# A change to a kernel

A Trainium2 kernel in raw Bass. Each change is traced through the code before it is run; then its result is given, and at the end why.

## The inputs

From the reference program:

~~~python
D_MODEL = 1024
BATCH = 1
SEQ = 256
DEPTH = 1
HEAD_DIM = D_MODEL // 16
N_FOX_HEADS = 8
N_MOBA_HEADS = 8
FOX_WIDTH = N_FOX_HEADS * HEAD_DIM
MOBA_WIDTH = N_MOBA_HEADS * HEAD_DIM
IN_COLS = 3 * FOX_WIDTH + N_FOX_HEADS + 3 * MOBA_WIDTH + 2 * D_MODEL
Q_BLOCK = 128
MOBA_BLOCK = 256
MOBA_TOPK = 3
MOBA_Q_CHUNK = 32
PEER_HEADS = 8
PEER_N_KEYS = 128
PEER_N_EXPERTS = PEER_N_KEYS * PEER_N_KEYS
PEER_TOPK = 16
PEER_QUERY_DIM = 256
PEER_HALF = PEER_QUERY_DIM // 2
PEER_TOKEN_CHUNK = 128
EPS = 1e-6
NEG = -1e30
kernel_name = "hybrid_fox_moba_peer_adaln_block"
_drawn_inputs = setup_inputs
def setup_inputs(seed: int = 0) -> dict:
    key = jax.random.key(seed)
    ks = jax.random.split(key, 20)
    D = D_MODEL
    nrm = lambda k, shape, s: jax.random.normal(k, shape, jnp.float32) * s
    return {
        "x": nrm(ks[0], (BATCH, SEQ, D), 1.0),
        "c": nrm(ks[1], (BATCH, D), 1.0),
        "w_ada": nrm(ks[2], (DEPTH, D, 6 * D), D ** -0.5),
        "b_ada": nrm(ks[3], (DEPTH, 6 * D), 0.02),
        "norm1_g": 1.0 + nrm(ks[4], (DEPTH, D), 0.05),
        "w_in": nrm(ks[5], (DEPTH, D, IN_COLS), D ** -0.5),
        "b_fgate": jnp.linspace(1.0, 4.0, N_FOX_HEADS, dtype=jnp.float32)[None, :] + nrm(ks[6], (DEPTH, N_FOX_HEADS), 0.1),
        "fox_q_g": 1.0 + nrm(ks[7], (DEPTH, HEAD_DIM), 0.05),
        "fox_k_g": 1.0 + nrm(ks[8], (DEPTH, HEAD_DIM), 0.05),
        "moba_q_g": 1.0 + nrm(ks[9], (DEPTH, HEAD_DIM), 0.05),
        "moba_k_g": 1.0 + nrm(ks[10], (DEPTH, HEAD_DIM), 0.05),
        "w_up_fox": nrm(ks[11], (DEPTH, FOX_WIDTH, D), FOX_WIDTH ** -0.5),
        "w_up_moba": nrm(ks[12], (DEPTH, MOBA_WIDTH, D), MOBA_WIDTH ** -0.5),
        "w_out": nrm(ks[13], (DEPTH, D, D), D ** -0.5),
        "norm2_g": 1.0 + nrm(ks[14], (DEPTH, D), 0.05),
        "w_peer_q": nrm(ks[15], (DEPTH, D, PEER_HEADS * PEER_QUERY_DIM), D ** -0.5),
        "peer_sub_keys": nrm(ks[16], (DEPTH, PEER_HEADS, 2, PEER_N_KEYS, PEER_HALF), PEER_HALF ** -0.5),
        "peer_u": nrm(ks[17], (DEPTH, PEER_N_EXPERTS, D), D ** -0.5),
        "peer_v": nrm(ks[18], (DEPTH, PEER_N_EXPERTS, D), (PEER_HEADS * PEER_TOPK) ** -0.5),
    }
def setup_inputs(seed=0):
    import zlib
    import numpy as np
    out = dict(_drawn_inputs(seed))
    spreads = {}
    factors = {'b_ada': 3.555,
     'norm1_g': 3.81,
     'fox_q_g': 8.0,
     'fox_k_g': 8.0,
     'moba_q_g': 8.0,
     'moba_k_g': 8.0,
     'norm2_g': 7.963}
    for name, (base, spread) in spreads.items():
        noise = np.random.default_rng([zlib.crc32(name.encode()), seed]).standard_normal(out[name].shape)
        drawn = base * np.exp(spread * noise) if base else spread * noise
        out[name] = jnp.asarray(drawn.astype(out[name].dtype))
    for name, factor in factors.items():
        out[name] = (out[name] * factor).astype(out[name].dtype)
    return out
~~~

## The kernel

This version passes the check below. Parts that the changes do not touch are left out, as marked.

~~~python
import math
from contextlib import ExitStack
import concourse.bass as bass
from concourse import mybir
F32 = mybir.dt.float32
F32R = mybir.dt.float32r
U32 = mybir.dt.uint32
I32 = mybir.dt.int32
ALU = mybir.AluOpType
ACT = mybir.ActivationFunctionType
AX_X = mybir.AxisListType.X
P = 128
EPS = 1e-6
NEG = -1e30
HD = 64
HEADS = 8
TOPK = 16
LISTS = 2 * HEADS
WIDE = 4
# ... lines 20 to 27 stand in the diff
QA, VA, KA, QB, KB, VB = range(6)
QK = (QA, KA, QB, KB)
NZ_QKV = 6
STEPS = HEADS + 3
NZ = 10
# ... lines 33 to 40 stand in the diff
ROWS = 2 * HEADS * TOPK
GROUPS = [[(0, 1), (1, 1), (2, 2), (4, 2), (6, 2)], [(0, 2), (2, 2), (4, 2), (6, 2)]]
SLOT = {
    "h2T1": 0,
    "queries": ((None, None, 1, 2, 7, 8, 14, 15), (4, 5, 10, 11, 17, 18, 24, 25)),
    "keys": ((None, 0, 4, 10, 18), (30, 38, 46, 54)),
    "pairs": ((None, 1, 6, 12, 20), (32, 40, 48, 56)),
# ... lines 48 to 54 stand in the diff
    for n in range(ROWS):
        while waiting and waiting[0][1] <= n:
            order.insert(0, waiting.pop(0)[0]) if n else order.append(waiting.pop(0)[0])
        name = order.pop(0)
        order.append(name)
        table.append((name, fills.get(name, 0), last.get(name)))
        fills[name] = fills.get(name, 0) + 1
        last[name] = n
# ... lines 63 to 69 left out
def z_order(tiles):
    items = []
    behind = []
# ... lines 73 to 86 stand in the diff
    items = [("xT", t, h) for t in range(tiles) for h in range(2)]
    items.append("ada_cols")
    items += [key for key in z_order(tiles) if key[0] != "qkT"]
# ... lines 90 to 121 left out
def block_kernel(nc, x, small, b_ada, b_fgate, ada_t, in_t, up_t, out_t, peer_t, keys_t, peer_uv, out):
    T, D = x.shape[1], x.shape[2]
    TILES = T // P
    KD = D // P
    HALF = D // 2
    NG = TILES * HEADS
    GW = HEADS * HD
    slopes = [2.0 ** (-8.0 * (h + 1) / HEADS) for h in range(HEADS)]
# ... lines 130 to 138 stand in the diff
    table = plan_buffers()
    with ExitStack() as ctx:
        def sb(name, shape, dt=F32):
            return ctx.enter_context(nc.sbuf_tensor(name, shape, dt))
        def sem(name):
            return ctx.enter_context(nc.semaphore(name))
        ring = sb("ring", [P, NW, KD, 512])
        qkT = sb("qkT", [P, 4, 4, T])
        v_sb = sb("v_sb", [P, TILES, 2, GW])
        with ExitStack() as first:
            def sb_first(name, shape):
                return first.enter_context(nc.sbuf_tensor(name, shape, F32R))
            hT_hi = sb_first("hT_hi", [P, KD, T])
            hT_lo = sb_first("hT_lo", [P, KD, T])
            w_hi = sb_first("w_hi", [P, NHI, 512])
            w_lo = sb_first("w_lo", [P, NLO, 512])
# ... lines 155 to 164 left out
        score = sb("score", [P, NS, T])
        pT = sb("pT", [P, 2, TILES, P])
        tmp = sb("tmp", [P, 2, 512])
        flat = score[:].rearrange("p a n -> p (a n)")
        qn = flat.rearrange("p (a n) -> p a n", n=512)
# ... lines 170 to 181 left out
        gain = sm[:, 72:76]
        wf = sm[:, 76:140].rearrange("p (k h) -> p k h", h=HEADS)
        group_no = {(t, n): n + t * len(GROUPS[0]) for t in range(TILES) for n in range(len(GROUPS[t]))}
        silu = sb("silu", [P, KD])
# ... lines 186 to 192 stand in the diff
        ones = sb("ones", [P, P])
        mask = sb("mask", [P, T])
        dist = sb("dist", [P, T])
        iota_i = sb("iota_i", [P, TOPK], I32)
        iota_f = sb("iota_f", [P, TOPK])
        ss = sb("ss", [P, TILES * HEADS])
        sq4 = sb("sq4", [P, 4])
        root_of_one = sb("root_of_one", [P, 1])
        nrm = sb("nrm", [P, 4, TILES * HEADS])
        mx = sb("mx", [P, 2, HEADS])
        rsum = sb("rsum", [P, 2, HEADS])
# ... lines 204 to 214 left out
        ps_y = ctx.enter_context(nc.psum_tensor("ps_y", [P, D], F32))
# ... lines 216 to 241 left out
        s_gate = sem("gate_product_ready")
        s_gz = sem("gate_logits_ready")
# ... lines 244 to 247 left out
        s_item = sem("psum_item_ready")
# ... lines 249 to 251 left out
        s_sq = sem("squares_ready")
# ... lines 253 to 257 left out
        s_fone = sem("one_plus_exp_ready")
        s_fln = sem("log_ready")
        s_F = sem("F_ready")
# ... lines 261 to 266 stand in the diff
        s_h_hi = sem("hT_hi_ready")
        s_h_lo = sem("hT_lo_ready")
        s_turned = sem("q_or_k_turned")
        s_turned_read = sem("q_or_k_in_sbuf")
        s_w_hi = sem("weights_hi_ready")
        s_w_lo = sem("weights_lo_ready")
        s_w_used = sem("weight_block_multiplied")
# ... lines 274 to 291 left out
        def bank(key):
            if key in turned_no:
                n = turned_no[key] % 2
                return ps_y[:, n * 512:(n + 1) * 512]
            return banks[plan[key] % NB]
        def await_item(eng, key):
            if key in turned_no:
                eng.wait_ge(s_turned, turned_no[key] + 1)
            else:
                eng.wait_ge(s_item, plan[key] + 1)
        def read(ins, key):
            return ins.then_inc(s_turned_read if key in turned_no else s_bank[plan[key] % NB], 1)
        def await_read(eng, key):
            if key in turned_no:
                eng.wait_ge(s_turned_read, turned_no[key] + 1)
            else:
                eng.wait_ge(s_bank[plan[key] % NB], plan[key] // NB + 1)
        def await_chunk_read(eng, n):
            what, m = chunks[n]
            if what == "ada" and m < ADA_FIRST:
                if m < ADA_FIRST - 1:
                    eng.wait_ge(s_summed, m + 1)
                else:
# ... lines 315 to 335 stand in the diff
                await_item(eng, {"0": ("o", 1, 1), "1": ("qp", 1, 5), "2": ("qp", 1, 3), "3": ("up", 1, 1, 1)}[name[1]])
        def gates_done(u):
            return [n // KD * TILES + t for n in gate_blocks(u) if n % KD == KD - 1 for t in range(TILES)]
        block = ctx.enter_context(nc.Block())
        @block.sync
        def _(sp):
            def chunk(n):
                what, m = chunks[n]
                if n >= NW:
                    await_chunk_read(sp, n - NW)
                dst = ring[:, n % NW, :, :]
                src = {"ada": ada_t, "z": in_t, "up": up_t, "out": out_t}[what][m]
                sp.dma_start(dst, src).then_inc(s_chunk[n % NW], 16)
            sp.dma_start(sm[:], small).then_inc(s_small, 16)
            chunk(0)
            sp.dma_start(x_sb[:], x[0].rearrange("(t p) d -> p t d", p=P)).then_inc(s_x, 16)
            for n in range(1, ADA_FIRST):
                chunk(n)
            sp.wait_ge(s_zero, 1)
            for r, at in enumerate((2, 4, 3, 5)):
# ... lines 356 to 362 stand in the diff
            await_item(sp, ("up", 1, 1, 0))
            sp.dma_start(peer_place[1], peer_t[1]).then_inc(s_peer[1], 16)
            await_item(sp, ("o", 1, 3))
            sp.dma_start(peer_place[2], peer_t[2]).then_inc(s_peer[2], 16)
            await_item(sp, ("qp", 1, 1))
            sp.dma_start(peer_place[3], peer_t[3]).then_inc(s_peer[3], 16)
            for t in range(TILES):
                for h in range(2):
                    cut = slice(h * HALF, (h + 1) * HALF)
                    sp.wait_ge(s_yrow, 2 * t + h + 1)
                    sp.dma_start(out[0, t * P:(t + 1) * P, cut], wide[:, cut]).then_inc(s_stored, 16)
            sp.wait_ge(s_stored, 32 * TILES)
        @block.gpsimd
        def _(pool):
# ... lines 377 to 379 left out
            pool.affine_select(out=ident[:], in_=ident[:], compare_op=ALU.not_equal, fill=1.0, base=0,
                               pattern=[[-1, P]], channel_multiplier=1).then_inc(s_const, 1)
            pool.memset(rows[:], 0.0).then_inc(s_zero, 1)
            pool.memset(mask[:], 0.0).then_inc(s_pool, 1)
            pool.memset(sel[:], 0.0).then_inc(s_pool, 1)
# ... lines 385 to 391 stand in the diff
            pool.tensor_copy(dist[:], dist_i).then_inc(s_pool, 1)
            pool.tensor_copy(iota_f[:], iota_i[:]).then_inc(s_const, 1)
            pool.wait_ge(s_pool, 7)
            pool.affine_select(out=dist[:], in_=dist[:], compare_op=ALU.is_ge, fill=-NEG, base=P,
                               pattern=[[-1, T]], channel_multiplier=1).then_inc(s_const, 1)
# ... lines 397 to 408 left out
        def _(dve):
            steps = [0]
            def link(ins):
                steps[0] += 1
                ins.then_inc(s_dve, 1)
                dve.wait_ge(s_dve, steps[0])
            roots = [0]
            def inverse_root(n, count):
                v, r, q, m = (nrm[:, j, 0:count] for j in range(4))
                roots[0] += 1
                dve.tensor_scalar(v, ss[:, 0:count], 1.0 / n, EPS, ALU.mult, ALU.add).then_inc(s_var, 1)
                dve.wait_ge(s_root, roots[0])
                link(dve.reciprocal(r, q))
                link(dve.tensor_tensor(m, r, r, ALU.mult))
                link(dve.tensor_tensor(m, m, v, ALU.mult))
                link(dve.tensor_scalar(m, m, -0.5, 1.5, ALU.mult, ALU.add))
                link(dve.tensor_tensor(v, r, m, ALU.mult))
            def partials(first, last):
                for j in range(first, last):
                    n, k = j // KD, j % KD
                    acc = sums[:, n % 2, :]
                    no = chunk_no["ada", n]
                    w = ring[:, no % NW, k, :]
                    if k == 0:
                        dve.wait_ge(s_chunk[no % NW], 16 * (no // NW + 1))
                        if n >= ADA_FIRST + 2:
                            await_item(dve, ("ada", n - 2))
                        r, h = (n - ADA_FIRST) // 2, n % 2
                        bias = rows[:, (0, 2, 1, 3)[r], h * HALF:(h + 1) * HALF]
                        link(dve.scalar_tensor_tensor(out=acc, in0=w, scalar=silu[:, 0:1], in1=bias,
                                                      op0=ALU.mult, op1=ALU.add))
                        continue
                    ins = dve.scalar_tensor_tensor(out=acc, in0=w, scalar=silu[:, k:k + 1], in1=acc,
                                                   op0=ALU.mult, op1=ALU.add)
                    if k < KD - 1:
                        link(ins)
# ... lines 445 to 456 stand in the diff
                acc = sums_first[:, n % 2, :]
                dve.wait_ge(s_chunk[n % NW], 16)
# ... lines 459 to 465 stand in the diff
                ins.then_inc(s_acc, 1)
            dve.wait_ge(s_small, 16)
            dve.wait_ge(s_sig, 1)
# ... lines 469 to 475 stand in the diff
                inverse_root(D, 1)
                if t:
                    await_item(dve, ("xT", t - 1, 1))
                dve.tensor_scalar(wide[:], x_sb[:, t, :], nrm[:, 0, 0:1], None, ALU.mult).then_inc(s_xn, 1)
                dve.wait_ge(s_xn, t + 1)
            for n in range(1, ADA_FIRST):
                partials_first(n)
            await_item(dve, "ada_cols")
# ... lines 484 to 486 left out
            await_read(dve, "ada_cols")
            dve.scalar_tensor_tensor(out=a1[:], in0=mod[:, 8:16], scalar=1.0, in1=cols[:, 8:16],
                                     op0=ALU.add, op1=ALU.mult).then_inc(s_a1, 1)
            dve.wait_ge(s_a1, 1)
            for k in range(KD):
# ... lines 492 to 494 left out
                if k % 4 == 3:
                    read(ins, key)
                else:
                    ins.then_inc(s_h, 1)
            def h_low():
                for n in range(KD // 2):
                    cut = slice(2 * n, 2 * n + 2)
# ... lines 502 to 508 stand in the diff
                read(dve.tensor_scalar(xs, bank("f")[0:HEADS, 0:T], bf[:, 0:1], None, ALU.add), "f")
                await_read(dve, "f")
                link(dve.scalar_tensor_tensor(out=a, in0=xs, scalar=-1.0, in1=xs, op0=ALU.mult, op1=ALU.min))
                dve.tensor_scalar(xs, xs, 0.0, None, ALU.min).then_inc(s_fneg, 1)
                dve.wait_ge(s_fneg, 1)
            def forget_gates():
                dve.wait_ge(s_fexp, 1)
                dve.tensor_scalar(b, b, 1.0, None, ALU.add).then_inc(s_fone, 1)
# ... lines 517 to 561 stand in the diff
                par = g
                for s in range(STEPS):
                    if s < HEADS:
                        key = ("S", t, g, s)
                        sl = score[:, s % NS, 0:nk]
                        await_item(dve, key)
                        if n0 + s >= NS:
                            o = n0 + s - NS
# ... lines 570 to 590 stand in the diff
                    await_read(dve, ("ada", n))
                for h in range(2):
                    key = ("g2", h)
                    await_item(dve, key)
                    cut = slice(h * HALF, (h + 1) * HALF)
                    read(dve.scalar_tensor_tensor(out=rows[:, 1, cut], in0=rows[:, 1, cut], scalar=1.0,
                                                  in1=bank(key)[:], op0=ALU.add, op1=ALU.mult), key)
                    await_read(dve, key)
            def up(t, c_):
                for g in range(2):
                    key = ("up", t, c_, g)
                    await_item(dve, key)
                    dve.wait_ge(s_sigmoid, 4 * t + 2 * c_ + g + 1)
                    read(dve.tensor_tensor(tmp[:, g, :], gates[:, t, 2 * g + c_, :], bank(key)[:], ALU.mult), key)
                    await_read(dve, key)
                if t:
                    await_item(dve, ("mixT", t - 1, c_))
                dve.tensor_tensor(wide[:, c_ * 512:(c_ + 1) * 512], tmp[:, 0, :], tmp[:, 1, :],
                                  ALU.add).then_inc(s_xn, 1)
# ... lines 610 to 664 left out
            def choose_experts(t, n):
                h, nh = GROUPS[t][n]
                nk = nh * TOPK
                tp = tv[:, 0:nh, :]
                at = t * P + h * TOPK
# ... lines 670 to 672 left out
                lo, hi, l2, h2_ = (pw[:, n, 0:nk] for n in range(4))
# ... lines 674 to 703 left out
            behind = {}
# ... lines 705 to 712 left out
            def dots(pair):
                for n in (2 * pair, 2 * pair + 1):
                    dve.wait_ge(s_uv[table[n][0]], 16 * (table[n][1] + 1))
                    at = n % (2 * TOPK)
# ... lines 717 to 754 left out
        def _(act):
            rooted = [0]
            def root(count):
                rooted[0] += 1
                act.wait_ge(s_var, rooted[0])
                act.activation(nrm[:, 2, 0:count], nrm[:, 0, 0:count], ACT.Sqrt).then_inc(s_root, 1)
            act.dma_start(bf[:], b_fgate.rearrange("a h -> h a")).then_inc(s_bf, 16)
            act.wait_ge(s_small, 16)
            act.activation(silu[:], cols[:, 0:KD], ACT.Sigmoid).then_inc(s_sig, 1)
            act.wait_ge(s_x, 16)
            for t in range(TILES):
                act.activation(tmp[:].rearrange("p a n -> p (a n)"), x_sb[:, t, :], ACT.Square,
                               accum_out=ss[:, 0:1]).then_inc(s_sq, 1)
# ... lines 768 to 777 left out
            def h_high():
                await_read(act, ("xT", 0, 1))
                await_read(act, ("xT", 1, 1))
                for n in range(KD // 2):
# ... lines 782 to 790 stand in the diff
                        await_block(act, j - NHI)
                    act.activation(w_hi[:, j % NHI, :], ring[:, no % NW, k, :], ACT.Copy).then_inc(s_w_hi, 1)
            def forget_logs():
                act.wait_ge(s_fneg, 1)
                act.activation(fx[:, 2, :], fx[:, 1, :], ACT.Exp).then_inc(s_fexp, 1)
                act.wait_ge(s_fone, 1)
                act.activation(fx[:, 1, :], fx[:, 2, :], ACT.Ln).then_inc(s_fln, 1)
            qk_items = [("z", a, b) for a in QK for b in range(TILES)]
            qk = 0
            behind = []
            def qk_out():
                c_, t = behind.pop(0)
                key = ("qkT", c_, t)
                await_item(act, key)
                place = QK.index(c_)
                ins = act.activation(qkT[:, place, :, t * P:(t + 1) * P],
                                     bank(key)[:].rearrange("p (a n) -> p a n", n=P), ACT.Copy,
                                     scale=gain[:, place:place + 1])
                read(ins, key)
            def row_out(n):
                key = ("ada", n)
                await_item(act, key)
# ... lines 813 to 820 stand in the diff
                    if c_ in QK:
                        if qk >= 2:
# ... lines 823 to 830 stand in the diff
                while behind and behind[0][0] < c_:
# ... lines 832 to 846 stand in the diff
                    act.wait_ge(s_gate, m + 1)
                    act.activation(gates[:, m % TILES, m // TILES, :], ps_y[:, (m % 2) * 512:(m % 2 + 1) * 512],
                                   ACT.Copy).then_inc(s_gz, 1)
            def sigmoids(t):
                act.wait_ge(s_gz, 4 * TILES)
# ... lines 852 to 855 left out
            def norm2_diagonals():
                for k in range(KD):
                    act.activation(diag[:, k, :], ident[:], ACT.Copy, scale=cols[:, 16 + k:17 + k]).then_inc(s_dg, 1)
            def attention(t, g):
                nk = (t + 1) * P
                n0 = (t * 2 + g) * HEADS
                for s in range(STEPS):
# ... lines 863 to 870 stand in the diff
                        await_item(act, key)
                        read(act.activation(pT[:, h % 2, 0:t + 1, :],
                                            bank(key)[:, 0:nk].rearrange("p (a n) -> p a n", n=P), ACT.Copy), key)
                    if 0 <= s - 3 < HEADS and (s - 3) % 2 == 1:
                        pair = (s - 3) // 2
                        key = ("y", t, g, pair)
                        await_item(act, key)
                        read(act.activation(yT[:, t, g, pair, :], bank(key)[:, 0:P], ACT.Copy), key)
                    between((2 * t + g) * STEPS + s)
            def to_tT(t, name, h):
                key = (name, t, h)
                await_item(act, key)
# ... lines 883 to 887 left out
            def queries(t, m):
                key = ("qp", t, m)
                await_item(act, key)
                read(act.activation(qp[:, m % 2, :, :],
                                    bank(key)[:, 0:2 * P].rearrange("p (a n) -> p a n", n=P), ACT.Copy), key)
                if scored(t, m):
                    key = ("sc", t, m)
                    first, width = scored(t, m)[0], 2 * P * len(scored(t, m))
# ... lines 896 to 905 left out
            def expert_weights(pair):
                first = 2 * pair
                at, two = first % (2 * TOPK), slice(first % TOPK, first % TOPK + 2)
# ... lines 909 to 911 left out
                for n in (first, first + 1):
                    c_ = n % TOPK
                    act.activation(ew[:, c_:c_ + 1], g_sb[:, n:n + 1], ACT.Copy,
                                   scale=gel[:, c_:c_ + 1]).then_inc(s_ew, 1)
                for n in (first, first + 1):
# ... lines 917 to 920 left out
                    act.activation(diag[:, n % ND, :], ident[:], ACT.Copy,
                                   scale=ew[:, c_:c_ + 1]).then_inc(s_diag, 1)
            behind = {}
# ... lines 924 to 956 left out
        def _(pe):
            def fill(key):
                n = plan[key]
                if n >= NB:
                    pe.wait_ge(s_bank[n % NB], n // NB)
                return banks[n % NB]
            def done(ins):
                return ins.then_inc(s_item, 1)
            def chunk(key):
                n = chunk_no[key]
                pe.wait_ge(s_chunk[n % NW], 16 * (n // NW + 1))
# ... lines 968 to 973 left out
            def ada_row(n):
                pe.wait_ge(s_acc, n + 1)
                done(pe.matmul(fill(("ada", n))[:], ones[:], sums[:, n % 2, :], start=True, stop=True))
            def ada_first(n):
                b = bank("ada_cols")
# ... lines 979 to 987 stand in the diff
                                    ones[:, 0:1], start=True, stop=True)
                if n < ADA_FIRST - 1:
                    ins.then_inc(s_summed, 1)
# ... lines 991 to 999 left out
            for n in range(1, ADA_FIRST):
                ada_first(n)
            def h_ready(t, k):
                if k % 4 == 3:
# ... lines 1004 to 1009 stand in the diff
                    for k in range(KD):
                        ins = pe.matmul(b[0:HEADS, 0:T], wf[:, k, :], hT[:, k, :], start=(k == 0), stop=(k == KD - 1))
                    done(ins)
                elif key == "Fcol":
                    pe.wait_ge(s_F, 1)
                    b = fill(key)
                    for t in range(TILES):
                        ins = pe.transpose(b[:, t * HEADS:(t + 1) * HEADS], fx[:, 1, t * P:(t + 1) * P],
                                           ident[0:HEADS, 0:HEADS])
                    done(ins)
                elif key[0] == "ada":
                    ada_row(key[1])
                elif key[0] == "z":
# ... lines 1023 to 1034 stand in the diff
                                done(ins)
                else:
                    await_read(pe, ("z",) + key[1:])
                    n = turned_no[key]
                    if n >= 2:
                        pe.wait_ge(s_turned_read, n - 1)
# ... lines 1041 to 1065 stand in the diff
                for j in gate_blocks(u):
                    gate_block(j)
            def norm2_rows():
# ... lines 1069 to 1075 left out
            def attention(t, g):
                nk = (t + 1) * P
                n0 = (t * 2 + g) * HEADS
                if t == 0:
                    for u in range(TILES):
                        await_read(pe, ("qkT", (QA, QB)[g], u))
                        await_read(pe, ("qkT", (KA, KB)[g], u))
                        await_read(pe, ("z", (VA, VB)[g], u))
                for s in range(STEPS):
                    if s < HEADS:
                        b = fill(("S", t, g, s))
                        at = HD * (s % 2)
                        q = qkT[at:at + HD, 2 * g, s // 2, t * P:(t + 1) * P]
# ... lines 1089 to 1095 stand in the diff
                        b = fill(("PT", t, g, h))
                        pe.wait_ge(s_prob, n0 + h + 1)
                        for m in range(t + 1):
                            ins = pe.transpose(b[:, m * P:(m + 1) * P], score[:, h % NS, m * P:(m + 1) * P], ident[:])
                        done(ins)
                    if 0 <= s - 3 < HEADS:
# ... lines 1102 to 1104 left out
                        await_read(pe, ("PT", t, g, h))
                        at = HD * (h % 2)
# ... lines 1107 to 1137 left out
            def queries(t, m):
# ... lines 1139 to 1141 left out
                for j in range(2):
                    at = m % 2 * 256 + j * P
# ... lines 1144 to 1159 left out
            behind = {}
# ... lines 1161 to 1165 left out
            def add_rows(pair):
                for n in (2 * pair, 2 * pair + 1):
                    first, last = n % P == 0, n % P == P - 1
# ... lines 1169 to 1203 left out
def kernel(**inputs):
# ... lines 1205 to 1216 left out
    at = [0, 1024, 512] + [f_at + 8 + n * 512 for n in range(7)]
# ... lines 1218 to 1234 left out
    for name in _INS:
        v = np.ascontiguousarray(data[name])
        arrays[f"in_{name}"] = v
        args.append(nc.dram_tensor(f"in_{name}", v.shape, mybir.dt.from_np(v.dtype), kind="ExternalInput").ap())
# ... lines 1239 to 1242 left out
~~~

## The check

Each version is built for the chip and then run in the instruction-level simulator with its race detector on. The run must end, and the outputs must be finite and agree with the reference within bounds. A version can fail by a data race, a semaphore race, a deadlock, NaN or inf, wrong values, a read of memory that it has not written, or a refusal by the build. The simulator fills memory that was never written with NaN and refuses most reads of bytes that still belong to an earlier tile. The race detector takes semaphore waits and drains, with what follows from them, as order. Queue order serves between TensorE's matmuls and transposes, except in the row-tile case below; on another engine it does not order a compute instruction's write after an earlier compute instruction's read, whatever the distance. It also counts as data races, when nothing orders them, two engines on one PSUM bank and 32-partition quadrant, reads included; two matmuls from different row tiles of one tiling mode into one bank and quadrant; and two Pool instructions in which different Q7 cores both read or both write the same 16 partitions, the cores being counted from each operand's start partition. A wait on an engine's compute instruction covers its earlier compute instructions. Most reads of SBUF or PSUM bytes last written under another tensor's name are refused, padding included.

## Change 1, to the kernel above

~~~diff
--- before.py
+++ after.py
@@ -20,8 +20,8 @@
 NARROW = 4
 NCAND = WIDE * TOPK + (TOPK - WIDE) * NARROW
 NW = 4
-NHI = 6
-NLO = 4
+NHI = 5
+NLO = 5
 ND = 8
 NB = 6
 NS = 4
@@ -33,8 +33,11 @@
 NGATE = NZ - NZ_QKV
 ADA = 12
 ADA_FIRST = 4
-ADA_SPLIT = 6
-ADA_LATE = {8: 10, 16: 11}
+ADA_SPLIT = (6, 6, 6, 7)
+FAST = (VA, KA, QB, KB) + tuple(range(NZ_QKV, NZ))
+FAST_QKV = 4
+ADA_DURING = {QA: 4, KA: 5, VB: 6}
+ADA_LATE = {8: 7, 16: 8, 24: 9, 32: 10, 40: 11}
 ADA_LATE_FIRST = min(ADA_LATE.values())
 ALL_STEPS = 4 * STEPS
 PAIRS = TOPK // 2
@@ -48,7 +51,7 @@
     "experts": ((None, 2, 8, 14, 22), (34, 42, 50, 58)),
 }
 BUFFERS = [("V", 0), ("E", 0), ("R3a", 0), ("R3b", 0), ("R0a", 0), ("R0b", 0),
-           ("R2a", 26), ("R2b", 27), ("R1a", 40), ("R1b", 41), ("Ka", 54), ("Kb", 55)]
+           ("R2a", 32), ("R2b", 33), ("R1a", 46), ("R1b", 47), ("Ka", 62), ("Kb", 63)]
 def plan_buffers():
     order, waiting = [], list(BUFFERS)
     fills, last, table = {}, {}, []
@@ -73,14 +76,14 @@
     for c in range(NZ_QKV):
         items += [("z", c, t) for t in range(tiles)]
         items += behind
-        if c == VA:
+        if c == QA:
             items.append("f")
+        if c == KB:
+            items.append("Fcol")
         behind = [("qkT", c, t) for t in range(tiles)] if c in QK else []
-        if c == KA:
-            items.append("Fcol")
-        if c:
-            items.append(("ada", ADA_FIRST + c - 1))
-    return items + behind + [("ada", ADA_FIRST + NZ_QKV - 1)]
+        if c in ADA_DURING and c != VB:
+            behind.append(("ada", ADA_DURING[c]))
+    return items + behind + [("ada", ADA_DURING[VB])]
 def query_items(t, m):
     return [("qp", t, m)] + [("sc", t, m)] * (len(scored(t, m)) > 0)
 def psum_plan(tiles):
@@ -130,9 +133,8 @@
     plan = psum_plan(TILES)
     assert TILES == 2 and KD == 8 and GW == 512 and NG * TOPK == ROWS
     chunks = [("ada", n) for n in range(ADA_FIRST)]
-    for n in range(ADA - ADA_FIRST):
-        chunks += [("z", n), ("ada", ADA_FIRST + n)]
-    chunks += [("z", n) for n in range(ADA - ADA_FIRST, NZ)]
+    chunks += [("z", QA), ("z", VA), ("ada", 4), ("z", KA), ("ada", 5), ("z", QB), ("ada", 6), ("z", KB), ("z", VB)]
+    chunks += [("z", 6), ("ada", 7), ("ada", 8), ("z", 7), ("ada", 9), ("z", 8), ("ada", 10), ("z", 9), ("ada", 11)]
     chunks += [("up", 0), ("up", 1), ("out", 0), ("out", 1)]
     chunk_no = {key: n for n, key in enumerate(chunks)}
     assert [chunk_no[key] % NW for key in (("up", 0), ("up", 1), ("out", 0), ("out", 1))] == [2, 3, 0, 1]
@@ -186,7 +188,7 @@
         mod = sb("mod", [P, 16])
         a1 = sb("a1", [P, KD])
         bf = sb("bf", [HEADS, 1])
-        fx = sb("fx", [HEADS, 4, T])
+        fx = sb("fx", [HEADS, 3, T])
         sel = sb("sel", [HEADS, HEADS, P])
         fcol = sb("fcol", [P, TILES, HEADS])
         ident = sb("ident", [P, P])
@@ -261,6 +263,7 @@
         s_dg = sem("column_diagonal_ready")
         s_sc_max = sem("score_max_ready")
         s_exp = sem("exp_ready")
+        s_recip = sem("inverse_of_sum_ready")
         s_prob = sem("prob_ready")
         s_h = sem("hT_blocks_ready")
         s_h1 = sem("second_tile_hT_blocks_ready")
@@ -315,21 +318,23 @@
                     await_item(eng, "ada_cols")
             elif what == "ada":
                 eng.wait_ge(s_acc, m + 1)
-            elif m < NZ_QKV:
+            elif m in FAST:
+                eng.wait_ge(s_w_lo, (FAST.index(m) + 1) * KD)
+            else:
                 await_item(eng, ("z", m, TILES - 1))
-            else:
-                eng.wait_ge(s_w_lo, (m - NZ_QKV + 1) * KD)
         def await_block(eng, j):
             n, k = j // KD, j % KD
             if k < KD - 1:
                 eng.wait_ge(s_w_used, n * (KD - 1) + k + 1)
+            elif n < FAST_QKV:
+                await_item(eng, ("z", FAST[n], TILES - 1))
             else:
-                eng.wait_ge(s_gate, (n + 1) * TILES)
+                eng.wait_ge(s_gate, (n - FAST_QKV + 1) * TILES)
         def await_first_use(eng, name):
             if name == "V":
                 await_item(eng, ("y", 1, 1, 3))
             elif name == "E":
-                await_block(eng, NGATE * KD - 1)
+                await_block(eng, len(FAST) * KD - 1)
             elif name[0] == "K":
                 await_item(eng, ("qp", 1, 7))
             else:
@@ -356,7 +361,7 @@
                 sp.dma_start(rows[0:1, r, :], b_ada[0:1, at * D:(at + 1) * D]).then_inc(s_bias, 16)
             for n in range(ADA_FIRST, len(chunks)):
                 chunk(n)
-            await_block(sp, NGATE * KD - 1)
+            await_block(sp, len(FAST) * KD - 1)
             sp.dma_start(skT[:], keys_t).then_inc(s_keys, 16)
             await_item(sp, ("S", 1, 1, HEADS - 1))
             sp.dma_start(peer_place[0], peer_t[0]).then_inc(s_peer[0], 16)
@@ -385,7 +390,7 @@
             pool.iota(dist_i, pattern=[[-1, T]], base=P, channel_multiplier=1).then_inc(s_pool, 1)
             pool.iota(iota_i[:], pattern=[[1, TOPK]], base=0, channel_multiplier=0).then_inc(s_pool, 1)
             pool.wait_ge(s_pool, 6)
-            pool.affine_select(out=mask[:], in_=mask[:], compare_op=ALU.is_ge, fill=NEG, base=P,
+            pool.affine_select(out=mask[:], in_=mask[:], compare_op=ALU.is_ge, fill=-NEG, base=P,
                                pattern=[[-1, T]], channel_multiplier=1).then_inc(s_const, 1)
             pool.affine_select(out=sel[:], in_=sel[:], compare_op=ALU.not_equal, fill=1.0, base=0,
                                pattern=[[-1, HEADS], [0, P]], channel_multiplier=1).then_inc(s_const, 1)
@@ -445,12 +450,12 @@
                     else:
                         ins.then_inc(s_acc, 1)
             def low_parts(first, last):
-                for j in range(first, min(last, NGATE * KD)):
+                for j in range(first, min(last, len(FAST) * KD)):
                     n, k = j // KD, j % KD
                     dve.wait_ge(s_w_hi, j + 1)
                     if j >= NLO:
                         await_block(dve, j - NLO)
-                    w = ring[:, chunk_no["z", NZ_QKV + n] % NW, k, :]
+                    w = ring[:, chunk_no["z", FAST[n]] % NW, k, :]
                     dve.tensor_tensor(w_lo[:, j % NLO, :], w, w_hi[:, j % NHI, :].bitcast(F32),
                                       ALU.subtract).then_inc(s_w_lo, 1)
             def partials_first(n):
@@ -459,7 +464,7 @@
                 if n >= 2:
                     dve.wait_ge(s_summed, n - 1)
                 ins = dve.tensor_scalar(acc, ring[:, n, 0, :], silu[:, 0:1], None, ALU.mult)
-                for k in range(1, ADA_SPLIT):
+                for k in range(1, ADA_SPLIT[n]):
                     link(ins)
                     ins = dve.scalar_tensor_tensor(out=acc, in0=ring[:, n, k, :], scalar=silu[:, k:k + 1],
                                                    in1=acc, op0=ALU.mult, op1=ALU.add)
@@ -469,7 +474,7 @@
             dve.tensor_tensor(silu[:], silu[:], cols[:, 0:KD], ALU.mult).then_inc(s_silu, 1)
             dve.wait_ge(s_silu, 1)
             for n in (0, 2):
-                link(dve.tensor_scalar(gain[:, n:n + 1], gain[:, n:n + 1], HD ** -0.5, None, ALU.mult))
+                link(dve.tensor_scalar(gain[:, n:n + 1], gain[:, n:n + 1], -HD ** -0.5, None, ALU.mult))
             partials_first(0)
             for t in range(TILES):
                 dve.wait_ge(s_sq, t + 1)
@@ -502,7 +507,7 @@
                     dve.wait_ge(s_h_hi, n + 1)
                     dve.tensor_tensor(hT_lo[:, cut, :], hT[:, cut, :], hT_hi[:, cut, :].bitcast(F32),
                                       ALU.subtract).then_inc(s_h_lo, 1)
-            xs, a, b, neg = (fx[:, n, :] for n in range(4))
+            xs, a, b = (fx[:, n, :] for n in range(3))
             def forget_logits():
                 dve.wait_ge(s_bf, 16)
                 await_item(dve, "f")
@@ -517,45 +522,57 @@
                 dve.wait_ge(s_fln, 1)
                 link(dve.tensor_tensor(xs, xs, a, ALU.subtract))
                 link(dve.memset(b, 1.0))
-                link(dve.tensor_tensor_scan(a, b, xs, 0.0, ALU.mult, ALU.add))
-                dve.tensor_scalar(neg, a, -1.0, None, ALU.mult).then_inc(s_F, 1)
+                dve.tensor_tensor_scan(a, b, xs, 0.0, ALU.mult, ALU.add).then_inc(s_F, 1)
+            z_seen = [0]
+            def norm_piece(c_, piece):
+                first = QK.index(c_) * TILES
+                if piece < TILES:
+                    t = piece
+                    dve.wait_ge(s_sq, TILES + first + t + 1)
+                    link(dve.tensor_reduce(ss[:, t * HEADS:(t + 1) * HEADS],
+                                           tmp[:, t, :].rearrange("p (h d) -> p h d", d=HD), AX_X, ALU.add))
+                elif piece == TILES:
+                    inverse_root(HD, TILES * HEADS)
+                elif piece <= 2 * TILES:
+                    t = piece - TILES - 1
+                    key = ("z", c_, t)
+                    if z_seen[0] >= 2:
+                        pc, pt = [(a, b) for a in QK for b in range(TILES)][z_seen[0] - 2]
+                        await_item(dve, ("qkT", pc, pt))
+                    ins = dve.tensor_tensor(
+                        qn[:, z_seen[0] % 2, :].rearrange("p (h d) -> p h d", d=HD),
+                        bank(key)[:].rearrange("p (h d) -> p h d", d=HD),
+                        nrm[:, 0, t * HEADS:(t + 1) * HEADS].unsqueeze(2).to_broadcast([P, HEADS, HD]), ALU.mult)
+                    read(ins, key)
+                    z_seen[0] += 1
             dve.wait_ge(s_bias, 4 * 16)
-            norms = 0
             for c_ in range(NZ_QKV):
-                partials((ADA_FIRST + c_) * KD, (ADA_FIRST + c_ + 1) * KD)
-                if c_ == VA:
+                if c_ == QA:
                     h_low()
+                    low_parts(0, NLO)
+                if c_ == KA:
                     forget_logits()
+                for k in range(KD):
+                    if c_ in FAST:
+                        j = FAST.index(c_) * KD + NLO + k
+                        low_parts(j, j + 1)
+                    if c_ - 1 in QK:
+                        norm_piece(c_ - 1, k)
+                    if c_ in ADA_DURING:
+                        j = ADA_DURING[c_] * KD + k
+                        partials(j, j + 1)
                 if c_ == QB:
+                    forget_gates()
+                if c_ == VB:
                     await_item(dve, "Fcol")
                     read(dve.tensor_copy(fcol[:].rearrange("p t h -> p (t h)"),
                                          bank("Fcol")[:, 0:TILES * HEADS]), "Fcol")
-                if c_ not in QK:
-                    continue
-                for t in range(TILES):
-                    dve.wait_ge(s_sq, TILES + norms + t + 1)
-                    link(dve.tensor_reduce(ss[:, t * HEADS:(t + 1) * HEADS],
-                                           tmp[:, t, :].rearrange("p (h d) -> p h d", d=HD), AX_X, ALU.add))
-                inverse_root(HD, TILES * HEADS)
-                for t in range(TILES):
-                    key = ("z", c_, t)
-                    if norms >= 2:
-                        pc, pt = [(a, b) for a in QK for b in range(TILES)][norms - 2]
-                        await_item(dve, ("qkT", pc, pt))
-                    ins = dve.tensor_tensor(
-                        qn[:, norms % 2, :].rearrange("p (h d) -> p h d", d=HD),
-                        bank(key)[:].rearrange("p (h d) -> p h d", d=HD),
-                        nrm[:, 0, t * HEADS:(t + 1) * HEADS].unsqueeze(2).to_broadcast([P, HEADS, HD]), ALU.mult)
-                    read(ins, key)
-                    norms += 1
-                if c_ == KA:
-                    forget_gates()
-            low_parts(0, NLO)
             def between(u):
                 first = ADA_LATE_FIRST * KD + u
                 partials(first, min(first + 1, ADA * KD))
                 for n in (gate_blocks(u - 1) if u else ()):
-                    low_parts(NLO + n, NLO + n + 1)
+                    j = FAST_QKV * KD + NLO + n
+                    low_parts(j, j + 1)
             def attention(t, g):
                 nk = (t + 1) * P
                 n0 = (t * 2 + g) * HEADS
@@ -570,21 +587,17 @@
                             await_item(dve, ("PT", o // (2 * HEADS), o // HEADS % 2, o % HEADS))
                         if g == 0:
                             ins = dve.scalar_tensor_tensor(out=sl, in0=bank(key)[:, 0:nk], scalar=fcol[:, t, s:s + 1],
-                                                           in1=mask[:, T - nk:T], op0=ALU.add, op1=ALU.add)
+                                                           in1=mask[:, T - nk:T], op0=ALU.subtract, op1=ALU.add)
                         else:
-                            ins = dve.scalar_tensor_tensor(out=sl, in0=dist[:, T - nk:T], scalar=-slopes[s],
+                            ins = dve.scalar_tensor_tensor(out=sl, in0=dist[:, T - nk:T], scalar=slopes[s],
                                                            in1=bank(key)[:, 0:nk], op0=ALU.mult, op1=ALU.add)
                         read(ins, key)
                         await_read(dve, key)
-                        link(dve.tensor_reduce(mx[:, par, s:s + 1], sl, AX_X, ALU.max))
-                        dve.tensor_scalar(mx[:, par, s:s + 1], mx[:, par, s:s + 1], -1.0, None,
-                                          ALU.mult).then_inc(s_sc_max, 1)
+                        dve.tensor_reduce(mx[:, par, s:s + 1], sl, AX_X, ALU.min).then_inc(s_sc_max, 1)
                     if 1 <= s <= HEADS:
                         o = s - 1
                         dve.wait_ge(s_exp, n0 + o + 1)
-                        link(dve.reciprocal(rsum[:, par, o:o + 1], rsum[:, par, o:o + 1]))
-                        po = score[:, o % NS, 0:nk]
-                        dve.tensor_scalar(po, po, rsum[:, par, o:o + 1], None, ALU.mult).then_inc(s_prob, 1)
+                        dve.reciprocal(rsum[:, par, o:o + 1], rsum[:, par, o:o + 1]).then_inc(s_recip, 1)
                     between((2 * t + g) * STEPS + s)
             def norm2_scale():
                 for n in (8, 9):
@@ -782,9 +795,9 @@
                     cut = slice(2 * n, 2 * n + 2)
                     act.activation(hT_hi[:, cut, :], hT[:, cut, :], ACT.Copy).then_inc(s_h_hi, 1)
             def round_weights(first, last):
-                for j in range(first, min(last, NGATE * KD)):
+                for j in range(first, min(last, len(FAST) * KD)):
                     n, k = j // KD, j % KD
-                    no = chunk_no["z", NZ_QKV + n]
+                    no = chunk_no["z", FAST[n]]
                     if k == 0:
                         act.wait_ge(s_chunk[no % NW], 16 * (no // NW + 1))
                     if j >= NHI:
@@ -813,8 +826,15 @@
                 r, h = (0, 2, 1, 3)[(n - ADA_FIRST) // 2], n % 2
                 read(act.activation(rows[:, r, h * HALF:(h + 1) * HALF], bank(key)[:], ACT.Copy), key)
             for c_ in range(NZ_QKV):
-                if c_ == VA:
+                if c_ == QA:
                     h_high()
+                    round_weights(0, NHI)
+                for k in range(KD):
+                    if c_ in FAST:
+                        j = FAST.index(c_) * KD + NHI + k
+                        round_weights(j, j + 1)
+                    if c_ - 1 in QK and k == TILES:
+                        root(TILES * HEADS)
                 for t in range(TILES):
                     key = ("z", c_, t)
                     await_item(act, key)
@@ -823,8 +843,6 @@
                             await_read(act, qk_items[qk - 2])
                         act.activation(tmp[:, qk % 2, :], bank(key)[:], ACT.Square).then_inc(s_sq, 1)
                         qk += 1
-                        if t == TILES - 1:
-                            root(TILES * HEADS)
                         behind.append((c_, t))
                     else:
                         read(act.activation(v_sb[:, t, 0 if c_ == VA else 1, :], bank(key)[:], ACT.Copy), key)
@@ -832,15 +850,15 @@
                     qk_out()
                 if c_ == KA:
                     forget_logs()
-                if c_:
-                    row_out(ADA_FIRST + c_ - 1)
+                if c_ - 1 in ADA_DURING:
+                    row_out(ADA_DURING[c_ - 1])
             while behind:
                 qk_out()
-            row_out(ADA_FIRST + NZ_QKV - 1)
-            round_weights(0, NHI)
+            row_out(ADA_DURING[VB])
             def between(u):
                 for n in (gate_blocks(u - 1) if u else ()):
-                    round_weights(NHI + n, NHI + n + 1)
+                    j = FAST_QKV * KD + NHI + n
+                    round_weights(j, j + 1)
                 if u in ADA_LATE:
                     row_out(ADA_LATE[u])
                 for m in gates_done(u):
@@ -863,8 +881,13 @@
                     if s < HEADS:
                         act.wait_ge(s_sc_max, n0 + s + 1)
                         sl = score[:, s % NS, 0:nk]
-                        act.activation(sl, sl, ACT.Exp, bias=mx[:, g, s:s + 1],
+                        act.activation(sl, sl, ACT.Exp, bias=mx[:, g, s:s + 1], scale=-1.0,
                                        accum_out=rsum[:, g, s:s + 1]).then_inc(s_exp, 1)
+                    if 1 <= s <= HEADS:
+                        o = s - 1
+                        act.wait_ge(s_recip, n0 + o + 1)
+                        po = score[:, o % NS, 0:nk]
+                        act.activation(po, po, ACT.Copy, scale=rsum[:, g, o:o + 1]).then_inc(s_prob, 1)
                     if 0 <= s - 2 < HEADS:
                         h = s - 2
                         key = ("PT", t, g, h)
@@ -979,9 +1002,10 @@
                 w = ring[:, n, :, :]
                 pe.wait_ge(s_chunk[n], 16)
                 for m in range(4):
-                    for k in range(ADA_SPLIT, KD):
+                    for k in range(ADA_SPLIT[n], KD):
                         pe.matmul(b[:, 4 * (ADA_FIRST + n) + m:4 * (ADA_FIRST + n) + m + 1],
-                                  w[:, k, m * P:(m + 1) * P], silu[:, k:k + 1], start=(k == ADA_SPLIT), stop=(k == KD - 1))
+                                  w[:, k, m * P:(m + 1) * P], silu[:, k:k + 1],
+                                  start=(k == ADA_SPLIT[n]), stop=(k == KD - 1))
                 pe.wait_ge(s_acc, n + 1)
                 for m in range(4):
                     ins = pe.matmul(b[:, 4 * n + m:4 * n + m + 1], sums_first[:, n % 2, m * P:(m + 1) * P],
@@ -1004,6 +1028,21 @@
                     await_read(pe, ("xT", t, k // 4))
                 else:
                     pe.wait_ge((s_h, s_h1)[t], k // 4 * 3 + k % 4 + 1)
+            def fast_block(j, spots, ready):
+                k = j % KD
+                if j < KD:
+                    pe.wait_ge(s_h_lo, k // 2 + 1)
+                hi, lo = w_hi[:, j % NHI, :], w_lo[:, j % NLO, :]
+                pe.wait_ge(s_w_lo, j + 1)
+                for t, spot in enumerate(spots):
+                    at = slice(t * P, (t + 1) * P)
+                    pe.matmul(spot, hT_hi[:, k, at], hi, start=(k == 0), stop=False)
+                    pe.matmul(spot, hT_lo[:, k, at], hi, start=False, stop=False)
+                    ins = pe.matmul(spot, hT_hi[:, k, at], lo, start=False, stop=(k == KD - 1))
+                    if k == KD - 1:
+                        ins.then_inc(ready, 1)
+                if k < KD - 1:
+                    ins.then_inc(s_w_used, 1)
             for key in z_order(TILES):
                 if key == "f":
                     b = fill(key)
@@ -1023,12 +1062,15 @@
                     c_, t = key[1:]
                     if t:
                         continue
+                    spots = [fill(("z", c_, t))[:] for t in range(TILES)]
+                    if c_ in FAST:
+                        for k in range(KD):
+                            fast_block(FAST.index(c_) * KD + k, spots, s_item)
+                        continue
                     w = chunk(("z", c_))
-                    spots = [fill(("z", c_, t))[:] for t in range(TILES)]
                     for k in range(KD):
                         for t in range(TILES):
-                            if c_ == QA:
-                                h_ready(t, k)
+                            h_ready(t, k)
                             ins = pe.matmul(spots[t], hT[:, k, t * P:(t + 1) * P], w[:, k, :],
                                             start=(k == 0), stop=(k == KD - 1))
                             if k == KD - 1:
@@ -1041,25 +1083,13 @@
                     for j in range(4):
                         ins = pe.transpose(bank(key)[:, j * P:(j + 1) * P], qn[:, n % 2, j * P:(j + 1) * P], ident[:])
                     ins.then_inc(s_turned, 1)
-            def gate_block(j):
-                n, k = j // KD, j % KD
-                if j == 0:
+            def gate_block(n):
+                j = FAST_QKV * KD + n
+                if n == 0:
                     pe.wait_ge(s_turned_read, len(turned_no))
-                    pe.wait_ge(s_h_lo, KD // 2)
-                elif k == 0:
-                    pe.wait_ge(s_gz, n * TILES)
-                hi, lo = w_hi[:, j % NHI, :], w_lo[:, j % NLO, :]
-                pe.wait_ge(s_w_lo, j + 1)
-                for t in range(TILES):
-                    at = slice(t * P, (t + 1) * P)
-                    spot = ps_y[:, t * 512:(t + 1) * 512]
-                    pe.matmul(spot, hT_hi[:, k, at], hi, start=(k == 0), stop=False)
-                    pe.matmul(spot, hT_lo[:, k, at], hi, start=False, stop=False)
-                    ins = pe.matmul(spot, hT_hi[:, k, at], lo, start=False, stop=(k == KD - 1))
-                    if k == KD - 1:
-                        ins.then_inc(s_gate, 1)
-                if k < KD - 1:
-                    ins.then_inc(s_w_used, 1)
+                elif n % KD == 0:
+                    pe.wait_ge(s_gz, n // KD * TILES)
+                fast_block(j, [ps_y[:, t * 512:(t + 1) * 512] for t in range(TILES)], s_gate)
             def between(u):
                 if u in ADA_LATE:
                     ada_row(ADA_LATE[u])
@@ -1089,7 +1119,7 @@
                         k = qkT[at:at + HD, 2 * g + 1, s // 2, 0:nk]
                         ins = pe.matmul(b[:, 0:nk], q, k, start=True, stop=(g == 1))
                         if g == 0:
-                            ins = pe.matmul(b[:, 0:nk], sel[:, s, :], fx[:, 3, 0:nk], start=False, stop=True)
+                            ins = pe.matmul(b[:, 0:nk], sel[:, s, :], fx[:, 1, 0:nk], start=False, stop=True)
                         done(ins)
                     if 0 <= s - 2 < HEADS:
                         h = s - 2
~~~

### Trace

1. Hunks in order.
- `NHI` 6→5, `NLO` 4→5: slots of `w_hi`, `w_lo`.
- `ADA_SPLIT` becomes a tuple. `FAST` lists eight z blocks in hi/lo form (VA, KA, QB, KB, 6..9). `ADA_DURING` and `ADA_LATE` are rescheduled.
- `BUFFERS` entry rows are later.
- `z_order`: f after QA, Fcol after KB, ada items moved.
- `chunks` reordered.
- `fx` 4→3 rows. New semaphore `s_recip`.
- `await_chunk_read`, `await_block`, `await_first_use` and the skT wait go by `FAST`.
- Mask fill sign flipped.
- DVE: `low_parts` over `FAST`, `partials_first` splits, gain negated, no `neg`, z loop rewritten with `norm_piece`, `forget_gates` moved to QB, attention on negated scores.
- ACT: `round_weights` over `FAST`, z loop with interleaved roundings and `root`, `row_out` moved, Exp with `scale=-1.0`, the row scaling moved here.
- PE: splits, `fast_block`, z items through it, `gate_block` through it, `fx[:, 1]` in the S product.

2. Ring order. By count: ada0-3 are 0..3, z0=4, z1=5, ada4=6, z2=7, ada5=8, z3=9, ada6=10, z4=11, z5=12, z6=13, ada7=14, ada8=15, z7=16, ada9=17, z8=18, ada10=19, z9=20, ada11=21, up 22 and 23, out 24 and 25. Modulo 4 the last four give 2, 3, 0, 1, so the assert holds. Release of a fast chunk is `s_w_lo >= (index+1)*KD`; `low_parts` itself waits `s_w_hi, j + 1`, so the ACT read is covered as well as the DVE read.

3. Signs. Is softmax preserved? `gain` 0 and 2 are the QA and QB places, so the product is -qk. For g=0, `fx[:, 1]` adds F_k, `ALU.subtract` takes off F_q, and the mask adds +1e30: exactly the old score negated. For g=1, slope*dist is added, and its fill is already +1e30. `ALU.min` is minus the old maximum, and Exp with scale -1 and bias min gives exp(S - max). ACTIVATE computes func(scale*in+bias), as the Trainium skill's page "ScalarE: Activation LUTs" states. The values agree.

4. `fx` rows. `xs, a, b` are rows 0, 1, 2. `forget_logs` uses rows 1 and 2, and the scan writes row 1 and increments `s_F`, for which the PE waits before Fcol. No reader of row 3 remains in the printed lines.

5. Attention scaling on ACT. `po` was written by ACT's Exp at step s-1. Is that same-engine read ordered? Exp raises `s_exp`, DVE waits for it and issues the reciprocal, which raises `s_recip`, and ACT waits `n0 + o + 1`. The chain closes through DVE, for `rsum` as well. For reuse of `rsum[:, g, 0]` at t=1: the Exp waits `s_sc_max` 17, whose DVE write follows item PT(0,1,4), which follows `s_prob` 13, after the copy for (0,0,0). Closed.

6. The z loop, PSUM first. Plan numbers: xT 0..3, ada_cols 4, z00 5, z01 6, f 7, z1 8 and 9, ada4 10, z2 11 and 12, z3 13 and 14, ada5 15, z4 16 and 17, Fcol 18. With NB=6, z20 needs z00 read; DVE reads that in `norm_piece(QA, 3)` during VA. z30 needs f read, which `forget_logits` does at the start of KA. These are available in order.

7. First trip, QA. ACT: `h_high()`, `round_weights(0, NHI)` for j=0..4, so `s_w_hi`=5. DVE: `h_low()`, `low_parts(0, 5)`, so `s_w_lo`=5, then ada4. The PE does z QA and f. ACT then squares z00 and z01.

8. Second trip, VA (index 0). ACT rounds j = 0*8+5+k = 5..12. For j=5, `await_block(act, 0)` wants `s_w_used` 1, and the PE's block 0 needs `s_w_lo` 1. DVE takes the same j; `norm_piece(QA, 0)` needs `s_sq` 3, given in QA. Piece 2 waits for `s_root`, and ACT issues `root` at k=2 after j=7, which needs block 2. At k=7, j=12 waits for block 7, i.e. item z(VA,1), and the PE needs `s_w_lo` 8 for that, present after k=2. The trip ends with `s_w_hi`=13. ACT then evacuates VA, turns QA, and `row_out(4)` is served, since ada4's partials finished in QA.

9. Middle trip, KA (index 1). ACT rounds j = 8+5+k = 13..20, ending at `s_w_hi`=21. DVE first runs `forget_logits()` (raising `s_fneg`), then low blocks 13..20 with ada5's partials. j=16 starts QB's chunk, number 9, released by `s_w_lo` 8. ACT squares the two KA tiles, since `await_read` of z(QA,t) was met in VA. Then comes the unchanged line `if c_ == KA: forget_logs()`.

10. Who serves that call? ACT's body is `act.wait_ge(s_fneg, 1)`, Exp with `then_inc(s_fexp, 1)`, `act.wait_ge(s_fone, 1)`, then Ln. `s_fneg` is there. `s_fone` is raised only by `dve.tensor_scalar(b, b, 1.0, ...)` in `forget_gates`. Before the change DVE called it at the end of KA. Now the call stands under `if c_ == QB:`, after the `for k in range(KD)` loop of QB.

11. Can DVE reach that call while ACT is stopped? DVE enters c_=QB, which is in `FAST` with index 2. At k=0, j = 2*8+5+0 = 21, and `low_parts(21, 22)` begins with `dve.wait_ge(s_w_hi, 22)`. ACT has issued roundings 0..20, which is 21 increments. The 22nd is `round_weights(21, 22)` in ACT's own QB trip, behind `wait_ge(s_fone, 1)` in program order. So ACT waits for DVE's `s_fone`, and DVE waits for ACT's 22nd `s_w_hi`. Nothing else printed raises either semaphore.

12. Could the start-up batch have put ACT further ahead? `round_weights(0, NHI)` gives 5, and each fast trip gives 8: 5+8+8=21. DVE consumes with `NLO`=5, and 5+8+8=21 as well. The two run in step, so no slack of one block exists. Does `min(last, len(FAST) * KD)` skip j=21? The limit is 64, so no. The cycle does not depend on timing.

13. What the others do then. The PE has `s_w_lo` 21, so it can finish KA (blocks 8..15) and begin QB, whose fill needs f read (done) and z10 read (done). It multiplies blocks 16..20, then stops at `s_w_lo` 22. SP stops on later chunks. No engine has an action that frees the pair.

14. Remaining places. `fast_block` raises `s_w_used` for k<7 and the ready semaphore at k=7, agreeing with `await_block`: n*7+k+1. `w_hi` slot reuse at j-5 is covered by the PE block, which follows the DVE read. ADA_LATE 7..11 at u=8, 16, 24, 32, 40 matches eight partials a chunk starting from u=0. `gate_blocks` and lines 155 to 164 are left out, so later overlays cannot be traced; those stages lie beyond the stop anyway. SBUF does not grow: `NHI+NLO` stays 10 and `fx` shrinks.

15. Weighing. The sign flip, ring order and score chain hold. The moved `forget_gates` closes a certain cycle between ACT (waiting for `s_fone` in KA) and DVE (waiting for `s_w_hi` 22 in QB) on every schedule. No earlier race or illegal operand was found in the printed lines up to that point. The forecast is a deadlock in the projection phase, before any attention runs.

Verdict before the run: it deadlocks (chance of passing: 3 in 100).

### Result

The version deadlocked.

~~~text
DeadlockException: Deadlock detected!
simulate(): machine quiescent with 46 timeline(s) still parked — deadlock:
  core 0 I-1428: parked on SemWait { wait: SyncWait { sync_type: semaphore, id: 152, ant_name: Some("weights_hi_ready"), wait_mode: sem_ge_imm, wait_value: Some(22), wait_reg: None }, receive_overhead_ns: 11 }
  core 0 I-153: parked on SemWait { wait: SyncWait { sync_type: semaphore, id: 123, ant_name: Some("psum_item_ready"), wait_mode: sem_ge_imm, wait_value: Some(107), wait_reg: None }, receive_overhead_ns: 8 }
  core 0 I-3512: parked on SemWait { wait: SyncWait { sync_type: semaphore, id: 138, ant_name: Some("one_plus_exp_ready"), wait_mode: sem_ge_imm, wait_value: Some(1), wait_reg: None }, receive_overhead_ns: 8 }
  core 0 I-5696: parked on SemWait { wait: SyncWait { sync_type: semaphore, id: 153, ant_name: Some("weights_lo_ready"), wait_mode: sem_ge_imm, wait_value: Some(22), wait_reg: None }, receive_overhead_ns: 29 }
[cut]
~~~

## Trying a fix

Steps 10 to 12 hold: I-3512 is ACT in `forget_logs` waiting for `one_plus_exp_ready` 1, I-1428 is DVE waiting for `weights_hi_ready` 22, and I-5696 is the PE behind DVE. ACT's call must follow `forget_gates` into the QB trip.

~~~diff
--- before.py
+++ after.py
@@ -849,5 +849,5 @@
                 while behind and behind[0][0] < c_:
                     qk_out()
-                if c_ == KA:
+                if c_ == QB:
                     forget_logs()
                 if c_ - 1 in ADA_DURING:
~~~

ACT now issues roundings 21 to 28 before it waits for `s_fone`, so DVE can finish its QB loop and serve `forget_gates`. The QB squares and KA turns need nothing later. `s_F` still precedes Fcol, which stands after KB, and the bank counts close. The remaining risk is a fault hidden behind the stop: the left-out overlays of the hi/lo slots, the shifted `BUFFERS` rows, or values under the wider hi/lo products. Chance of passing: 84 in 100.

The patched version failed with a data race.

~~~text
RaceCondition: Single-core race (core 0)
READ(fcol) without proper synchronization with prior op WRITE(fcol) which is DVE instruction #166, but this READ is only synchronized with DVE instructions through #165.
Prior Instruction I-1567 : DVE TensorCopy wait:S[psum_item_ready]>=19 out=[dt.float32@fcol_set:[[16, 128], [1, 16]]] in=[dt.float32@bank0_set:[[512, 128], [1, 16]]]  update:S[bank_read0]++1
Current Instruction I-1569 : DVE TensorScalarPtr wait:S[psum_item_ready]>=23 out=[dt.float32@score_set:[[1024, 128], [1, 128]]] in=[dt.float32@bank4_set:[[512, 128], [1, 128]], dt.float32@fcol_set:[[16, 128], [1, 1]], dt.float32@mask_set+128:[[256, 128], [1, 128]]] op0=AluOpType.subtract reverse0=False op1=AluOpType.add reverse1=False apply_transpose=False is_tensor_scalar_addr=False is_scalar_tensor_tensor=True is_tensor_tensor_scan=False negate_second_output=False  update:S[bank_read4]++1
~~~

### A second try, on top of the first

The first fault is gone: the run passes the projections and stops at a second fault it hid. I-1567 is DVE's copy into `fcol`, instruction #166. I-1569 is the first score, S(0,0,0), reading `fcol` as its scalar, synchronised only through #165. Its wait for item 23 follows the projection reads but not the copy: plan number 18 raises bank 0, and item 22 fills bank 4. The change set this off by moving the copy from the QB trip, where later round trips covered it, to the end of VB, just before attention; queue order does not serve. The repair has to make DVE wait for its own copy. `await_read(dve, "Fcol")` asks `bank_read0` for 18 // 6 + 1 = 4, the reads of items 0, 6, 12 and 18. Placed beside the copy, it covers all heads and both tiles.

~~~diff
--- before.py
+++ after.py
@@ -568,4 +568,5 @@
                     read(dve.tensor_copy(fcol[:].rearrange("p t h -> p (t h)"),
                                          bank("Fcol")[:, 0:TILES * HEADS]), "Fcol")
+                    await_read(dve, "Fcol")
             def between(u):
                 first = ADA_LATE_FIRST * KD + u
~~~

Bank 0 reaches 4 only with the copy, since item 18 is filled after item 12 was read and item 24 comes later, so the wait covers #166. DVE waits only for an instruction it has issued, hence no new cycle. The printed mins, reciprocals and score scalings each have a semaphore before their readers. Attention, the later `ADA_LATE` rows and the left-out overlays are still unrun, and any of them may hide a third fault. Chance of passing: 80 in 100.

The patched version passed the check.

The run confirms both repairs together: the cycle is gone, and the read of `fcol` is ordered; the patched version was not run on a chip. The patch cures both faults and adds no order beyond need. No printed place shows another slip to mend.

## Why change 1 failed

Each engine has its own instruction stream and comes to its waits in program order, so the call that answers a wait must not need anything that stands behind that wait. The older kernel called `forget_gates()` at the end of KA, and its weight rounding came only after the whole z loop, so nothing DVE needed to reach that call lay behind ACT's wait. A chip would hang too, since no schedule brings either semaphore to the awaited value.

The second rule is that on DVE queue order does not make a write ready for the engine's own next read; a semaphore wait or a drain must. The Trainium skill's page "VectorE: DVE Perf Modes" gives a per-partition scalar read stale in that way. Before the change the copy into `fcol` stood in the QB trip, before that trip's norm steps. The links of `inverse_root` then made DVE wait for later instructions of its own, and such a wait covers the earlier ones.

The trace in hindsight. Steps 10 to 12 decided the first result, and they hold; step 13's halt of the PE is confirmed. The trace did not take up DVE's `fcol` copy, moved to VB and read by DVE as a scalar in the first score. The first try's run shows that this lack fails by itself once the cycle is gone. Step 14 left the later overlays open because of left-out lines; the patched version passes with them as they are.

To carry over. When a call that answers another engine's wait is moved to a later loop trip, and new per-block handshakes are interleaved in the same loops, count each engine's increments up to its blocking wait and compare them with what the answering engine must consume before it reaches the call. For each write that moves along with it, find the wait that now stands between the write and its first reader on the same engine.
